# A change to a kernel

A Trainium2 kernel in Tile. Each change is traced through the code before it is run; then its result is given, and at the end why.

## The inputs

From the reference program:

~~~python
D_MODEL = 1024
BATCH = 1
SEQ = 512
DEPTH = 2
DEC_BATCH = 8
DEC_SEQ = 4
PAST_LEN = 256
PAGE_SIZE = 128
HEAD_DIM = 64
N_HEADS = D_MODEL // 128
N_KV_HEADS = max(2, N_HEADS // 4)
Q_PER_KV = N_HEADS // N_KV_HEADS
ATT_WIDTH = N_HEADS * HEAD_DIM
KV_WIDTH = N_KV_HEADS * HEAD_DIM
N_KV_STREAMS = 6
N_CACHED_STREAMS = 4
CMP_LEN = 32
CMP_STRIDE = 16
CMP_HIDDEN = 2 * HEAD_DIM
SEL_BLOCK = 64
SEL_TOPK = 16
N_LOCAL_BLOCKS = 2
WINDOW = 512
Q_BLOCK = 128
FORCED_SCORE = 1e4
POOL_WINDOWS = (2, 4, 8, 16)
N_POOL_GROUPS = 4
POOL_WIDTH = D_MODEL // 4
POOL_GROUP = POOL_WIDTH // N_POOL_GROUPS
POOL_MAX = 16
CONV_WIDTH = 3
CONV_DIM = D_MODEL // 4
D_FF = ((8 * D_MODEL // 3 + 127) // 128) * 128
ROPE_THETA = 10000.0
EPS = 1e-6
IN_SPLITS = (POOL_WIDTH, ATT_WIDTH, N_KV_STREAMS * KV_WIDTH, 3 * N_HEADS, CONV_DIM, CONV_DIM, CONV_DIM, D_MODEL, D_MODEL, D_MODEL)
IN_WIDTH = sum(IN_SPLITS)
kernel_name = 'nsa_pool_conv_hybrid_step'
~~~

The reference program's inputs, by name, type and shape:

~~~text
x_prompt: float32 [1, 512, 1024]
x_sample: float32 [8, 4, 1024]
cache_kv: float32 [2, 20, 128, 4, 2, 64]
cache_win: float32 [2, 8, 256, 2, 2, 64]
state_pool: float32 [2, 8, 15, 256]
state_conv: float32 [2, 8, 2, 256]
state_ffn: float32 [2, 8, 2, 2816]
page_table: int32 [8, 2]
norm_mix: float32 [2, 1024]
w_in: float32 [2, 1024, 5400]
pool_w: float32 [2, 4, 64, 64]
pool_scale: float32 [2, 256]
cmp_pe: float32 [2, 2, 32, 64]
cmp_w1: float32 [2, 2, 2048, 128]
cmp_w2: float32 [2, 2, 128, 64]
conv_w: float32 [2, 3, 256]
w_br_pool: float32 [2, 256, 1024]
w_br_nsa: float32 [2, 512, 1024]
w_br_conv: float32 [2, 256, 1024]
w_out: float32 [2, 1024, 1024]
norm_ffn: float32 [2, 1024]
ffn_up: float32 [2, 1024, 5632]
ffn_conv: float32 [2, 3, 2816]
ffn_down: float32 [2, 2816, 1024]
norm_final: float32 [1024]
~~~

## The kernel

This version passes the check below. Parts that the changes do not touch are left out, as marked.

~~~python
import numpy as np
import concourse.bass as bass
import concourse.tile as tile
from concourse import mybir
F32 = mybir.dt.float32
F32R = mybir.dt.float32r
I32 = mybir.dt.int32
AF = mybir.ActivationFunctionType
OP = mybir.AluOpType
AX = mybir.AxisListType
LABEL = None
L = 2
D = 1024
KT = 8
NP = 512
NS = 8
ND = 4
NT = NP + NS * ND
HF = NT // 2
PAST = 256
DFF = 2816
FT = DFF // 128
NPG = 20
NEG = -1.0e30
EXT = 2 + NP + NS * 6
CBW = NS * 128 + 256 + 16
NBLK = NS * 16 + 32 + 1
CHUNKS = ((0, 4), (4, 8), (8, 12), (12, 16), (16, 19), (19, 22))
O_POOL, O_Q, O_KV, O_NG = 0, 256, 768, 1536
O_CB, O_CC, O_CX = 1560, 1816, 2072
O_GP, O_GN, O_GC = 2328, 3352, 4376
POOLW = (2, 4, 8, 16)
def _cols(spec):
    off, out = 0, {}
    for name, n in spec:
        out[name] = (off, off + n)
        off += n
    return out, off
NM, NM_W = _cols([("g_mix", 16), ("g_ffn", 16), ("g_fin", 8)])
S1, S1_W = _cols([("pscale", 2), ("convw", 6), ("pe", 64), ("st_conv", 32), ("st_pool", 240)])
S2, S2_W = _cols([("ffnw", 66), ("st_ffn", 352)])
CS, CS_W = _cols([("ident", 128), ("causal", 128), ("mcmp", 128), ("gsel", 8), ("invc", 32)])
C1, C1_W = _cols([("cosc", NBLK), ("sinc", NBLK)])
C2, C2_W = _cols([("mext", 128), ("pick", 256)])
Z_TILES = ([O_KV + 0, O_KV + 128, O_KV + 256, O_KV + 512]
# ... lines 46 to 49 left out
def _consts():
    out = [np.zeros((128, w), np.float32) for w in (CS_W, C1_W, C2_W)]
    def put(name, a):
        for c, cols in zip(out, (CS, C1, C2)):
            if name in cols:
                s, e = cols[name]
                c[:a.shape[0], s:e] = a.reshape(a.shape[0], -1)
# ... lines 57 to 60 left out
    pos = np.concatenate([np.arange(NP), np.tile(PAST + np.arange(ND), NS)]).astype(np.float32)
    ang = (pos[None, :] * iv[:, None]).astype(np.float32).astype(np.float64)
    rope = np.stack([np.cos(ang), np.sin(ang) * sg]).astype(np.float32)
    pc = np.concatenate([np.tile(16 * np.arange(16) + 31, NS), 16 * np.arange(32) + 31, [0]]).astype(np.float32)
# ... lines 65 to 79 left out
    pk = np.zeros((32, 2, 128), np.float32)
# ... lines 81 to 90 left out
def pack(inp):
    f = {k: np.asarray(v) for k, v in inp.items()}
    A = np.ascontiguousarray
# ... lines 94 to 100 left out
    def put(l, name, a):
        d, cols = (s1, S1) if name in S1 else (s2, S2)
        s, e = cols[name]
        d[l, :, s:e] = a.reshape(128, e - s)
    def fm(v):
        return v.reshape(-1, 128).T
# ... lines 107 to 109 left out
    for l in range(L):
# ... lines 111 to 117 left out
        put(l, "st_ffn", f["state_ffn"][l].reshape(NS, 2, FT, 128).transpose(3, 2, 0, 1))
    out["norms"], out["sm1"], out["sm2"] = nm, s1, s2
    out["pt"] = A(f["page_table"].reshape(1, 16))
    c = f["cache_kv"]
# ... lines 122 to 132 left out
    for t in Z_TILES:
        if isinstance(t, tuple):
            b = O_Q + t[1] * 64
            m = np.concatenate([wi[:, :, b:b + 64], wi[:, :, b + 256:b + 320]], axis=2)
        else:
            m = wi[:, :, t:t + 128]
        tiles.append(m.reshape(L, KT, 128, 128).transpose(0, 2, 1, 3))
    out["w_in"] = A(np.stack(tiles, axis=1))
    out["w_ng"] = A(wi[:, :, O_NG:O_NG + 24].reshape(L, KT, 128, 24).transpose(0, 2, 1, 3))
    def mt(a):
        k, n = a.shape[1] // 128, a.shape[2] // 128
        return a.reshape(L, k, 128, n, 128).transpose(0, 3, 2, 1, 4)
# ... lines 145 to 148 left out
    out["up"] = A(mt(f["ffn_up"]))
    out["down"] = A(mt(f["ffn_down"]))
    pw = np.zeros((L, 128, 2, 128), np.float32)
    for g in range(4):
# ... lines 153 to 162 left out
OUTS = {
    "yT": (128, KT, NT), "kvT": (L, 4, 128, NT), "wT": (L, 2, 128, NT), "wcK": (L, 128, NS * PAST),
    "wcV": (L, 128, NS * 256), "poP": (L, 2, 128, 15), "poS": (L, 2, 128, NS * 15),
    "co": (L, 128, 2, 18), "fo": (L, 128, FT, 18),
}
def unpack(r):
    y = r["yT"].transpose(2, 1, 0).reshape(NT, D)
    y_p = y[:NP].reshape(1, NP, D)
    y_s = y[NP:].reshape(NS, ND, D)
    kv = r["kvT"].transpose(0, 3, 1, 2).reshape(L, NT, 4, 2, 64)
    kv_p = kv[:, :NP].reshape(L, 1, NP, 4, 2, 64)
    kv_s = kv[:, NP:].reshape(L, NS, ND, 4, 2, 64)
    wn = r["wT"].transpose(0, 3, 1, 2).reshape(L, NT, 2, 2, 64)
    win_p = wn[:, :NP].reshape(L, 1, NP, 2, 2, 64)
    kc = r["wcK"].reshape(L, 2, 64, NS, PAST).transpose(0, 3, 4, 1, 2)
    vc = r["wcV"].reshape(L, 128, NS, 2, 128).transpose(0, 2, 3, 1, 4).reshape(L, NS, PAST, 2, 64)
    win_s = np.concatenate([np.stack([kc, vc], axis=3), wn[:, NP:].reshape(L, NS, ND, 2, 2, 64)], axis=2)
    po_p = r["poP"].transpose(0, 3, 1, 2).reshape(L, 1, 15, 256)
    po_s = r["poS"].reshape(L, 2, 128, NS, 15).transpose(0, 3, 4, 1, 2).reshape(L, NS, 15, 256)
    def st(a, n):
        a = a.transpose(0, 3, 2, 1).reshape(L, 18, n)
        return a[:, :2].reshape(L, 1, 2, n), a[:, 2:].reshape(L, NS, 2, n)
    co_p, co_s = st(r["co"], 256)
    fo_p, fo_s = st(r["fo"], DFF)
    C = np.ascontiguousarray
    return tuple(C(a) for a in (y_p, y_s, kv_p, kv_s, win_p, win_s, po_p, po_s, co_p, co_s, fo_p, fo_s))
class Task:
    def __init__(self, name, evac, w, x, m, pre, mode, stage):
        self.name, self.evac, self.w, self.x, self.m = name, evac, w, x, m
        self.pre, self.mode, self.stage = pre, mode, stage
class Trunk:
    def __init__(self, tc, ins, outs, ctx, slots=47, work=9, fill=1.6, look=3, lag=3, pk=(0, 4), np_=4, nps=2, pm=7):
        self.tc, self.nc, self.i, self.o = tc, tc.nc, ins, outs
        pool = lambda name, **k: ctx.enter_context(tc.tile_pool(name=name, **k))
        self.cp = pool("cp", bufs=1)
        self.wp = pool("wp", bufs=4)
        self.bp = pool("bp", bufs=3)
        self.tp = pool("tp", bufs=slots)
        self.kp = pool("kp", bufs=work)
        self.dp = pool("dp", bufs=1, space=bass.MemoryType.DRAM)
        self.sp = pool("sp", bufs=2)
        self.ps = pool("ps", bufs=1, space=bass.MemoryType.PSUM)
        self.n = 0
        self.pk, self.np_, self.nps, self.pm = pk, np_, nps, pm
        self.fill, self.look, self.lag = fill, look, lag
    def nm(self, p):
        self.n += 1
        return f"{p}{self.n}"
    def T(self, w=NT, dt=F32):
        return self.tp.tile([128, w], dt, tag="T", name=self.nm("t"))
    def W(self, w=NT, dt=F32, tag="W", bufs=None):
        return self.kp.tile([128, w], dt, tag=tag, bufs=bufs, name=self.nm(tag))
    def B(self, w=2592, dt=F32):
        return self.bp.tile([128, w], dt, tag="B", name=self.nm("b"))
    def S(self, w, tag, dt=F32):
        return self.sp.tile([128, w], dt, tag=tag, bufs=1 if w >= 90 and tag not in ("cm", "pg") else 2, name=self.nm(tag))
    def psum(self, tag, bufs):
        return self.ps.tile([128, 512], F32, tag=tag, bufs=bufs, name=self.nm("p" + tag))
    def G(self):
        return self.psum("g", 3)
    def PS(self):
        return self.psum("s", self.nps)
    def PT(self):
        return self.psum("t", 4 - self.nps)
    def PO(self):
        return self.psum("o", 1)
    def c(self, name):
        for t, cols in ((self.cst, CS), (self.cst1, C1), (self.cst2, C2)):
            if name in cols:
                s, e = cols[name]
                return t[:, s:e]
    def sm(self, name):
        t, cols = (self.sm1, S1) if name in S1 else (self.sm2, S2)
        s, e = cols[name]
        return t[:, s:e]
    def load(self, ap, n, m=128):
        raw = self.wp.tile([128, 8, 128], F32, tag="raw", bufs=2, name=self.nm("wr"))
        r = raw.rearrange("p a b -> p (a b)")[:, :n * m].rearrange("p (a b) -> p a b", b=m)
        self.nc.sync.dma_start(r, ap)
        return r
    def weights(self, ap, n, m=128, whole=False, fill=False):
# ... lines 244 to 248 left out
        for k0 in range(0, n, 4):
            k1 = min(n, k0 + 4)
            hi = self.wp.tile([128, 4, 128], F32R, tag="hi", name=self.nm("wh"))
            lo = self.wp.tile([128, 4, 128], F32R, tag="lo", name=self.nm("wl"))
            h = hi.rearrange("p a b -> p (a b)")[:, :(k1 - k0) * m].rearrange("p (a b) -> p a b", b=m)
            w = lo.rearrange("p a b -> p (a b)")[:, :(k1 - k0) * m].rearrange("p (a b) -> p a b", b=m)
            nc.scalar.copy(h, r[:, k0:k1])
            (nc.gpsimd if fill and k0 in self.pk else nc.vector).tensor_sub(w, r[:, k0:k1], h)
            out += [(h[:, k], w[:, k]) for k in range(k1 - k0)]
        return out
    def mm3(self, p, w, x, cs, m, a, b):
        (wh, wl), (xh, xl) = w, x
        self.nc.tensor.matmul(p[:m, :HF], wh, xh[:, cs], start=a, stop=False)
        self.nc.tensor.matmul(p[:m, :HF], wh, xl[:, cs], start=False, stop=False)
        self.nc.tensor.matmul(p[:m, :HF], wl, xh[:, cs], start=False, stop=b)
    def half(self, p, hf, w, x, m):
        cs = slice(hf * HF, hf * HF + HF)
        for k in range(len(w)):
            self.mm3(p, w[k], x[k], cs, m, k == 0, k == len(w) - 1)
            yield 0.354
    def halves(self, ps, fn, m=128):
        for hf in range(2):
            fn(ps[hf][:m, :HF], slice(hf * HF, hf * HF + HF))
    def split(self, src, scale=None, w=NT):
        hi, lo = self.T(w, F32R), self.T(w, F32R)
        if scale is None:
            self.nc.scalar.copy(hi, src)
            self.nc.vector.tensor_sub(lo, src, hi)
        else:
            self.nc.scalar.activation(hi, src, AF.Copy, scale=scale)
            self.nc.vector.scalar_tensor_tensor(lo, src, scale, hi, op0=OP.mult, op1=OP.subtract)
        return hi, lo
    def square_sum(self, x, k, by, add):
        nc = self.nc
        q = self.T() if k == 0 or add is None else self.W()
        if by is nc.scalar:
            nc.scalar.square(q, x)
        else:
            by.tensor_mul(q, x, x)
        if k == 0:
            self.acc, self.side = q, None
        elif add is None:
            self.side = q
        else:
            a = self.side if add is nc.gpsimd and self.side is not None else self.acc
            add.tensor_add(a, a, q)
        if k == KT - 1 and self.side is not None:
            nc.vector.tensor_add(self.acc, self.acc, self.side)
    def rstd_sum(self):
        LABEL and LABEL("rsum")
        nc = self.nc
        p = self.PO()
        for j in range(5):
            t0 = 128 * j if j < 4 else NT - 128
            nc.tensor.matmul(p[:, j:j + 1], self.acc[:, t0:t0 + 128], self.ones[:, 0:1], start=True, stop=True)
        v, y, t = self.S(5, "nv"), self.S(5, "ny"), self.S(5, "nt")
        it = self.S(5, "ni", I32)
        nc.vector.tensor_scalar(v, p[:, 0:5], 1.0 / D, 1e-6, op0=OP.mult, op1=OP.add)
        nc.vector.tensor_scalar(it, v.bitcast(I32), 1, None, op0=OP.logical_shift_right)
        nc.vector.tensor_scalar(y.bitcast(I32), it, -1.0, float(0x5f3759df), op0=OP.mult, op1=OP.add)
        for _ in range(3):
            nc.vector.scalar_tensor_tensor(t, y, -0.5, y, op0=OP.mult, op1=OP.mult)
            nc.vector.tensor_mul(t, t, v)
            nc.vector.scalar_tensor_tensor(y, t, 1.5, y, op0=OP.add, op1=OP.mult)
        self.ry = y
    def rstd_rows(self):
        LABEL and LABEL("rrow")
        nc = self.nc
        out, y = self.T(), self.ry
        p1, p2 = self.PO(), self.PT()
        for j in range(4):
            nc.tensor.transpose(p1[:, 128 * j:128 * j + 128], y[:, j:j + 1].to_broadcast([128, 128]), self.ident)
        nc.tensor.transpose(p2[:, 0:128], y[:, 4:5].to_broadcast([128, 128]), self.ident)
        nc.scalar.copy(out[:, 0:NP], p1)
        nc.scalar.copy(out[:, NP:NT], p2[:, 96:128])
        self.r = out
    def setup(self):
        nc, i = self.nc, self.i
        self.cst = self.cp.tile([128, CS_W], F32, name="cst")
        self.norms = self.cp.tile([128, NM_W], F32, name="norms")
        self.ones = self.cp.tile([128, 2], F32, name="ones")
        self.ptt = self.cp.tile([1, 16], I32, name="ptt")
        self.cst1 = self.cst2 = None
        nc.sync.dma_start(self.norms, i["norms"])
        nc.vector.memset(self.ones, 1.0)
        self.x = [self.T() for _ in range(KT)]
        for k in range(KT):
            nc.sync.dma_start(self.x[k], i["xT"][:, k])
            if k == 1:
                self.ahead(1)
        self.ahead(2)
        nc.sync.dma_start(self.cst, i["cst"])
        nc.sync.dma_start(self.ptt, i["pt"])
        self.ident = self.c("ident")
    def page(self, j):
        return self.nc.sync.value_load(self.ptt[0:1, j:j + 1], min_val=0, max_val=NPG - 1)
    def pages_cmp(self, l):
        nc = self.nc
        cb = [self.B(), self.B()]
        self.cb = [b.rearrange("p (g w) -> p g w", g=2) for b in cb]
    def pages_some(self, l, js):
        nc = self.nc
        for j in js:
            v = self.page(j)
            for st in range(2):
                nc.sync.dma_start(self.cb[st][:, :, 64 * j:64 * j + 64],
                                  self.i["pgA"][l, bass.ds(v, 1), :, st].rearrange("o p g n -> p (o g) n"))
    def sample_kv(self, l, G):
        nc, i, o = self.nc, self.i, self.o
        s, w = self.B(2048), self.B(2048)
        for n in range(8):
            v = self.page(8 * G + n)
            for b, a in ((0, "pgK"), (1024, "pgV")):
                nc.sync.dma_start(s[:, b + 128 * n:b + 128 * n + 128], i[a][l, bass.ds(v, 1)].rearrange("o p n -> p (o n)"))
        g = slice(1024 * G, 1024 * G + 1024)
        for b, a, c in ((0, "winK", "wcK"), (1024, "winV", "wcV")):
            nc.sync.dma_start(w[:, b:b + 1024], i[a][l, :, g])
            nc.sync.dma_start(o[c][l, :, g], w[:, b:b + 1024])
        return s, w
    def z_raw(self, ps):
        z = self.W()
        self.halves(ps, lambda p, cs: self.nc.vector.tensor_mul(z[:, cs], p, self.r[:, cs]))
        return z
    def z_rope(self, ps):
        nc = self.nc
        z, s, t = self.W(), self.W(), self.T()
        self.halves(ps, lambda p, cs: nc.scalar.copy(z[:, cs], p))
        for a, b in ((0, 32), (32, 0), (64, 96), (96, 64)):
            nc.sync.dma_start(s[a:a + 32], z[b:b + 32])
        nc.vector.tensor_mul(t, z, self.cosr)
        nc.gpsimd.tensor_mul(s, s, self.sinr)
        nc.vector.tensor_add(t, t, s)
        return t
    def k_stack(self, kr, off):
        nc = self.nc
        out = []
        for g in range(2):
            a, b = slice(64 * g, 64 * g + 64), slice(64 - 64 * g, 128 - 64 * g)
            k = self.T(off + NP, F32R)
            nc.scalar.copy(k[a, off:], kr[a, 0:NP])
            nc.vector.tensor_sub(k[b, off:], kr[a, 0:NP], k[a, off:])
            out.append(k)
        return out
    def v_stack(self, z):
        LABEL and LABEL("vst")
        nc = self.nc
        p = self.PT()
        for b in range(4):
            nc.tensor.transpose(p[:, 128 * b:128 * b + 128], z[:, 128 * b:128 * b + 128], self.ident)
        p = p.rearrange("p (b g d) -> p b g d", b=4, g=2)
        out = []
        for g in range(2):
            v = self.T(512, F32R).rearrange("p (b n) -> p b n", b=4)
            nc.scalar.copy(v[:, :, 0:64], p[:, :, g])
            nc.vector.tensor_sub(v[:, :, 64:128], p[:, :, g], v[:, :, 0:64])
            out.append(v)
        return out
    def cmp_prompt(self, st, z):
        nc = self.nc
        cb = self.cb[st]
        for g in range(2):
            for par in range(2):
                nc.gpsimd.tensor_copy(cb[64 * par:64 * par + 64, g, NS * 128:NS * 128 + 256],
                                      z[64 * g:64 * g + 64, par:NP:2])
        pe = self.sm("pe").rearrange("p (s g c) -> p s g c", s=2, g=2)
        nc.gpsimd.tensor_copy(cb[:, :, NS * 128 + 256:], pe[:, st])
    def compress(self, st, w):
        LABEL and LABEL("cmp")
        p = self.PS()
        cb = self.cb[st]
        for c in range(16):
            self.nc.tensor.matmul(p[:, :2 * NBLK], w[:, c], cb[:, :, c:c + 8 * (NBLK - 1) + 1:8],
                                  start=c == 0, stop=c == 15)
        return p
    def gelu(self, p):
# ... lines 424 to 426 left out
        W = 2 * NBLK
# ... lines 428 to 432 left out
        nc.scalar.activation(t, u, AF.Tanh, scale=0.7978845608028654)
        nc.vector.scalar_tensor_tensor(u, t, 1.0, h, op0=OP.add, op1=OP.mult)
        return u
    def cmp_k(self, hid):
        LABEL and LABEL("cmpk")
        nc = self.nc
        W = 2 * NBLK
        p1, p2 = self.PS(), self.PS()
# ... lines 441 to 476 left out
    def seq6(a, m0, m1):
        return a[:, 2 + NP:EXT].rearrange("p (s t) -> p s t", s=NS)[:, :, m0:m1]
    @staticmethod
    def seq4(a):
        return a[:, NP:NT].rearrange("p (s t) -> p s t", s=NS)
    def ext_conv(self, e, w):
        nc = self.nc
        y = self.W(EXT)
        n = EXT - 2
        nc.scalar.activation(y[:, 0:n], e[:, 0:n], AF.Copy, scale=w[:, 0:1])
        nc.vector.scalar_tensor_tensor(y[:, 0:n], e[:, 1:n + 1], w[:, 1:2], y[:, 0:n], op0=OP.mult, op1=OP.add)
        nc.vector.scalar_tensor_tensor(y[:, 0:n], e[:, 2:n + 2], w[:, 2:3], y[:, 0:n], op0=OP.mult, op1=OP.add)
        return y
    def ext_prefix(self, e, st):
        nc = self.nc
        nc.gpsimd.memset(e[:, 0:2], 0.0)
        nc.gpsimd.tensor_copy(self.seq6(e, 0, 2), st.rearrange("p (s t) -> p s t", s=NS))
    def ext_last(self, e, o):
        nc = self.nc
        nc.gpsimd.tensor_copy(o[:, 0:2], e[:, NP:NP + 2])
        nc.gpsimd.tensor_copy(o[:, 2:18].rearrange("p (s t) -> p s t", s=NS), self.seq6(e, 4, 6))
    def conv_mix(self, j, zc, zx, zb):
        nc, l = self.nc, self.l
        e = self.W(EXT)
        self.ext_prefix(e, self.sm("st_conv")[:, 16 * j:16 * j + 16])
        nc.gpsimd.tensor_mul(e[:, 2:2 + NP], zc[:, 0:NP], zx[:, 0:NP])
        nc.gpsimd.tensor_mul(self.seq6(e, 2, 6), self.seq4(zc), self.seq4(zx))
        self.ext_last(e, self.coO[:, j])
        y = self.ext_conv(e, self.sm("convw")[:, 3 * j:3 * j + 3])
        o = self.W()
        nc.gpsimd.tensor_mul(o[:, 0:NP], y[:, 0:NP], zb[:, 0:NP])
        nc.gpsimd.tensor_mul(self.seq4(o), self.seq6(y, 0, 4), self.seq4(zb))
        return self.split(o)
    def pool_mix(self, j, ps):
# ... lines 511 to 526 left out
        for step in range(2 if j == 0 else 4):
# ... lines 528 to 535 left out
            if h >= 0:
                P = slice(64 * h, 64 * h + 64)
                W = POOLW[2 * j + h]
# ... lines 539 to 546 left out
    def pool_map(self, j, pd):
        LABEL and LABEL("pmap")
        nc = self.nc
        hi, lo = self.T(NT, F32R), self.T(NT, F32R)
        sc = self.sm("pscale")[:, j:j + 1]
        for hf in range(2):
            cs = slice(hf * HF, hf * HF + HF)
            p = self.PS()
            nc.tensor.matmul(p[:, :HF], self.pw[:, j], pd[:, cs], start=True, stop=True)
            nc.scalar.activation(hi[:, cs], p[:, :HF], AF.Copy, scale=sc)
            nc.vector.scalar_tensor_tensor(lo[:, cs], p[:, :HF], sc, hi[:, cs], op0=OP.mult, op1=OP.subtract)
        self.yp[j] = (hi, lo)
    def nsa_gates(self, ps):
        nc = self.nc
        z = self.W()
        self.halves(ps, lambda p, cs: nc.vector.tensor_mul(z[0:24, cs], p, self.r[0:24, cs]), 24)
        nc.scalar.activation(z[0:24], z[0:24], AF.Tanh, scale=0.5)
        nc.vector.tensor_scalar(z[0:24], z[0:24], 0.5, 0.5, op0=OP.mult, op1=OP.add)
        return z
    def nsa_rows(self, z):
        LABEL and LABEL("nrow")
        nc = self.nc
        p = self.PT()
        for i in range(4):
            nc.tensor.transpose(p[:, 24 * i:24 * i + 24], z[0:24, 128 * i:128 * i + 128], self.ident[0:24, 0:24])
        nc.tensor.transpose(p[0:32, 96:120], z[0:24, NP:NT], self.ident[0:24, 0:24])
        self.gate = self.S(96, "gate").rearrange("p (i b h) -> p i b h", i=4, b=3)
        nc.vector.tensor_copy(self.gate, p[:, 0:96].rearrange("p (i b h) -> p i b h", i=4, b=3))
        gt = self.S(24, "gt")
        nc.vector.tensor_copy(gt[0:32], p[0:32, 96:120])
        self.gt32 = gt
    def nsa_sample(self):
        LABEL and LABEL("nsmp")
        nc, gt = self.nc, self.gt32
        p = self.PT()
        for G in range(2):
            nc.tensor.matmul(p[:, 24 * G:24 * G + 24], self.c("pick")[0:32, 128 * G:128 * G + 128], gt[0:32],
                             start=True, stop=True)
        t = self.S(48, "gq").rearrange("p (a h) -> p a h", h=8)
        nc.vector.tensor_mul(t, p[:, 0:48].rearrange("p (a h) -> p a h", h=8),
                             self.c("gsel")[:, None, :].to_broadcast([128, 6, 8]))
        self.gs = self.S(6, "gs")
        nc.vector.reduce_sum(self.gs, t, axis=AX.X)
    def sample_prep(self):
        LABEL and LABEL("smpp")
        nc = self.nc
        q = self.T(256)
        self.qbd = q.rearrange("p (s g r t) -> p s g r t", s=NS, g=2, r=4)
        nc.gpsimd.memset(q, 0.0)
        for g in range(2):
            a = slice(64 * g, 64 * g + 64)
            for r in range(4):
                nc.gpsimd.tensor_scalar(self.qbd[a, :, g, r], self.seq4(self.q[r][a]), 0.125, None, op0=OP.mult)
# ... lines 600 to 623 left out
        pm = self.W(512)
# ... lines 625 to 651 left out
        pt, p2 = self.W(512), self.W(256)
# ... lines 653 to 688 left out
    def head_rows(self, h, kk, i):
        LABEL and LABEL("hs")
        nc = self.nc
        kd = (self.ksel, self.kwin)[kk][h["g"]]
        def scores(c0, n):
            p = self.PS()
            for u, q in enumerate(h["q"]):
                nc.tensor.matmul(p[:, :n], q[:, 128 * i:128 * i + 128], kd[:, c0:c0 + n], start=u == 0, stop=u == 1)
            return p
# ... lines 698 to 707 left out
        p, c0, m = pr[-1]
        nc.vector.tensor_add(p[:, c0 + m - 128:c0 + m], p[:, c0 + m - 128:c0 + m], self.c("causal"))
        for u, (p, c0, m) in enumerate(pr):
# ... lines 711 to 715 left out
        for u, (p, c0, m) in enumerate(pr):
# ... lines 717 to 739 left out
    def head_cmp(self, h):
# ... lines 741 to 751 left out
        nc.vector.tensor_mul(lc, lc, self.gate[:, :, 0, h["hd"]])
        nc.vector.tensor_tensor(cm3, cm3, bc(lc), op=OP.mult)
    def head_cmp_turn(self, h):
        LABEL and LABEL("hct")
        nc = self.nc
        p = self.PT()
        for i in range(4):
            nc.tensor.transpose(p[0:32, 128 * i:128 * i + 128], h["cm3"][:, i], self.ident)
        c = self.W(512, F32R, "C", 1)
        nc.scalar.copy(c[0:32], p[0:32])
        nc.vector.tensor_sub(c[32:64], p[0:32], c[0:32])
        h["c"] = c
    def head_out(self, h, kk):
        LABEL and LABEL("ho")
        nc, g, r = self.nc, h["g"], h["r"]
        if kk == 0:
            o = h["o"] = self.PO()
            nc.tensor.matmul(o, self.vc[0:64, g], h["c"][0:64], start=True, stop=False)
        o, v, pt = h["o"], (self.vsel, self.vwin)[kk][g], h["t", kk]
        for j in (3, 2, 1, 0):
            w = 128 * (4 - j)
            for u, c0 in enumerate((640 * j, 2048 - 512 * j)):
                nc.tensor.matmul(o[:, 128 * j:512], v[:, j], pt[:, c0:c0 + w], start=False,
                                 stop=kk == 1 and j == 0 and u == 1)
        if kk == 1:
            a = slice(64 * g, 64 * g + 64)
            t = self.W(512)
            nc.scalar.copy(t[0:64], o[64:128])
            nc.vector.tensor_add(h["y"][a, 0:NP], o[0:64], t[0:64])
            if g == 1:
                self.yn[r] = self.split(h["y"])
    def attention(self, l):
        nc, i = self.nc, self.i
        hid = []
        for st in range(2):
            w = self.B(2048).rearrange("p (c n) -> p c n", c=16)
            nc.sync.dma_start(w, i["cw1"][l, st])
            yield 6.0
            p = self.compress(st, w)
            hid.append(self.gelu(p))
        yield 2.0
        self.cmp_k(hid[0])
# ... lines 794 to 798 left out
        for G in range(2):
            yield from self.sample_attn(G)
            if G == 0:
                self.kv.append(self.sample_kv(l, 1))
                yield 2.0
        units = [(n, kk, b) for n in range(8) for kk in range(2) for b in range(4)]
        heads = {0: self.head_q(0)}
        lag = self.lag
        for u in range(len(units) + lag + 3):
            if u < len(units):
                n, kk, b = units[u]
                self.head_rows(heads[n], kk, b)
                if kk == 1 and b == 1 and n < 7:
                    heads[n + 1] = self.head_q(n + 1)
                if kk == 0 and b == 3:
                    self.head_cmp(heads[n])
                yield self.fill / 2
            if 0 <= u - lag < len(units):
                n, kk, b = units[u - lag]
                self.head_turn(heads[n], kk, b)
                yield self.fill / 2
            if 0 <= u - lag - 2 < len(units):
                n, kk, b = units[u - lag - 2]
                if (kk, b) == (0, 3):
                    self.head_cmp_turn(heads[n])
                    yield self.fill / 2
            for d, k1 in ((lag + 4, 0), (lag + 1, 1)):
                if 0 <= u - d < len(units) and units[u - d][1:] == (k1, 3):
                    self.head_out(heads[units[u - d][0]], k1)
    def tasks(self, l):
        nc, i = self.nc, self.i
        T = []
        h = lambda: self.h
        def add(name, evac, w, x=h, m=128, pre=None, mode=None, stage="rest"):
            T.append(Task(f"{name}.{l}", evac, w, x, m, pre, mode, stage))
        def zt(m):
            return (i["w_in"][l, m], 8)
        def store(name, j, t):
            nc.sync.dma_start(self.o[name][l, j], t)
        def begin():
            self.l = l
            self.kc_tables = None
            self.sm1, self.cst1, self.cst2 = self.T(S1_W), self.T(C1_W), self.T(C2_W)
            for t, a in ((self.sm1, i["sm1"][l]), (self.cst1, i["cst1"]), (self.cst2, i["cst2"])):
                nc.sync.dma_start(t, a)
            self.pw = self.T(256).rearrange("p (a b) -> p a b", a=2)
            nc.sync.dma_start(self.pw, i["poolw"][l])
            self.w2 = self.T(384).rearrange("p (a b) -> p a b", a=3)
            nc.sync.dma_start(self.w2, i["cw2"][l])
            self.E = self.T(256).rearrange("p (s e) -> p s e", s=NS)
            self.Ev = self.T(256).rearrange("p (s e) -> p s e", s=NS)
            nc.gpsimd.memset(self.E, 0.0)
            nc.gpsimd.memset(self.Ev, 0.0)
# ... lines 852 to 858 left out
            for t, u in ((self.cosr, 0), (self.sinr, 1)):
                nc.sync.dma_start(t, i["rope"][u])
            self.pages_cmp(l)
        def raw_kv(j):
            def evac(ps):
                if j == 0:
                    nc.gpsimd.tensor_mul(self.cosr, self.cosr, self.r)
                    nc.gpsimd.tensor_mul(self.sinr, self.sinr, self.r)
                z = self.z_raw(ps)
                store("kvT", j, z)
                self.cmp_prompt(j, z)
            return evac
        add("zkc", raw_kv(0), zt(0), pre=begin, mode="norm", stage="z")
        add("zvc", raw_kv(1), zt(1), stage="z")
        pages = lambda a: lambda: self.pages_some(l, range(a, min(a + 3, 16)))
        def rope_k(name, out, j, off, e0):
            def evac(ps):
                z = self.z_rope(ps)
                store(out, j, z)
                setattr(self, name, self.k_stack(z, off))
                nc.gpsimd.tensor_copy(self.E[:, :, e0:e0 + 4], self.seq4(z))
            return evac
        add("zks", rope_k("ksel", "kvT", 2, 32, 16), zt(2), pre=pages(0), stage="z")
        add("zkw", rope_k("kwin", "wT", 0, 0, 20), zt(3), pre=pages(3), stage="z")
        def rope_q(r):
            def evac(ps):
                self.q[r] = self.z_rope(ps)
            return evac
        for r in range(4):
            add("zq", rope_q(r), zt(4 + r), pre=pages(6 + 3 * r), stage="z")
        def raw_v(name, out, j, e0):
            def evac(ps):
                z = self.z_raw(ps)
                store(out, j, z)
                nc.gpsimd.tensor_copy(self.Ev[:, :, e0:e0 + 4], self.seq4(z))
                self.later(1, lambda: setattr(self, name, self.v_stack(z)))
            return evac
        add("zvs", raw_v("vsel", "kvT", 3, 16), zt(8), stage="z")
        add("zvw", raw_v("vwin", "wT", 1, 20), zt(9), stage="z")
        def gates(ps):
            z = self.nsa_gates(ps)
            self.later(2, lambda: self.nsa_rows(z))
            self.later(3, self.nsa_sample)
        add("zng", gates, (i["w_ng"][l], 8), m=24, stage="z")
        def conv(j, nme):
            def evac(ps):
                self.zz[nme] = self.z_raw(ps)
                if nme == "b":
                    self.yc[j] = self.conv_mix(j, self.zz["c"], self.zz["x"], self.zz["b"])
                    if j == 1:
                        nc.sync.dma_start(self.o["co"][l], self.coO)
            return evac
        for j in range(2):
            for u, nme in enumerate("cxb"):
                add("zconv", conv(j, nme), zt(10 + 3 * j + u), stage="z" if j == 0 and u == 0 else "fill")
        def gate(key, m):
            def evac(ps):
                t = self.T() if self.mg[m] is None else self.W()
                self.halves(ps, lambda p, cs: nc.vector.tensor_mul(t[:, cs], p, self.r[:, cs]))
                nc.scalar.activation(t, t, AF.Tanh, scale=0.5)
                self.gt[key, m] = t
            return evac
        def branch(key, m):
            def evac(ps):
                t = self.gt.pop((key, m))
                self.halves(ps, lambda p, cs: nc.vector.scalar_tensor_tensor(t[:, cs], t[:, cs], 1.0, p,
                                                                             op0=OP.add, op1=OP.mult))
                if self.mg[m] is None:
                    self.mg[m] = t
                elif key == "n":
                    nc.vector.tensor_add(t, self.mg[m], t)
                    self.mg[m] = self.split(t, 0.5)
                else:
                    nc.gpsimd.tensor_add(self.mg[m], self.mg[m], t)
            return evac
        def pair(key, z0, k0, x, m0=0, m1=8):
            for m in range(m0, m1):
                add("gate", gate(key, m), zt(z0 + m), stage="fill")
                add("branch", branch(key, m), (i["br_a"][l, m, :, k0:k0 + 2], 2), x=x, stage="fill")
        pair("c", 18, 0, lambda: self.yc, 0, 6)
        def pool(j):
            def evac(ps):
                pd = self.pool_mix(j, ps)
                self.later(self.pm, lambda: self.pool_map(j, pd))
            return evac
        for j in range(2):
            add("zpool", pool(j), zt(16 + j), stage="fill")
        pair("c", 18, 0, lambda: self.yc, 6, 8)
        pair("p", 26, 2, lambda: self.yp)
        yn = lambda: self.yn
        add("gate", gate("n", 0), zt(34), stage="fill")
        add("gate", gate("n", 1), zt(35), stage="fill")
        def x_back():
            self.x = [self.T() for _ in range(KT)]
            for k in range(KT):
                nc.sync.dma_start(self.x[k], i["xT"][:, k] if l == 0 else self.xs[:, k])
        for m in range(8):
            add("branch", branch("n", m), (i["br_n"][l, m], 4), x=yn, pre=x_back if m == 7 else None)
            if m < 6:
                add("gate", gate("n", m + 2), zt(34 + m + 2))
        def update(m, gname):
            def evac(ps):
                self.halves(ps, lambda p, cs: nc.vector.tensor_add(self.x[m][:, cs], self.x[m][:, cs], p))
                if gname is not None:
                    self.norm_tile(m, l, gname)
            return evac
        for m in range(8):
            add("out", update(m, "g_ffn"), (i["w_out"][l, m], 8), x=lambda: self.mg, mode="k" if m == 0 else None)
        def begin_ffn():
            self.f = [None] * FT
            self.sm2 = self.T(S2_W)
            nc.sync.dma_start(self.sm2, i["sm2"][l])
            self.foO = self.T(18 * FT).rearrange("p (k n) -> p k n", k=FT)
        def up_a(m):
            def evac(ps):
                e = self.W(EXT)
                self.ext_prefix(e, self.sm("st_ffn")[:, 16 * m:16 * m + 16])
                q = NP - HF
                nc.vector.tensor_mul(e[:, 2:2 + HF], ps[0][:, :HF], self.r[:, 0:HF])
                nc.vector.tensor_mul(e[:, 2 + HF:2 + NP], ps[1][:, :q], self.r[:, HF:NP])
                nc.vector.tensor_mul(self.seq6(e, 2, 6), ps[1][:, q:HF].rearrange("p (s t) -> p s t", s=NS),
                                     self.seq4(self.r))
                self.ext_last(e, self.foO[:, m])
                y = self.ext_conv(e, self.sm("ffnw")[:, 3 * m:3 * m + 3])
                t = self.W(EXT)
                n = EXT - 2
                nc.scalar.activation(t[:, :n], y[:, :n], AF.Tanh, scale=0.5)
                nc.vector.scalar_tensor_tensor(t[:, :n], t[:, :n], 1.0, y[:, :n], op0=OP.add, op1=OP.mult)
                self.f[m] = t
            return evac
        def up_b(m):
            def evac(ps):
                z, t, f = self.W(), self.f[m], self.W()
                self.halves(ps, lambda p, cs: nc.vector.scalar_tensor_tensor(z[:, cs], p, 0.5, self.r[:, cs],
                                                                             op0=OP.mult, op1=OP.mult))
                nc.gpsimd.tensor_mul(f[:, 0:NP], t[:, 0:NP], z[:, 0:NP])
                nc.gpsimd.tensor_mul(self.seq4(f), self.seq6(t, 0, 4), self.seq4(z))
                self.f[m] = self.split(f)
                if m == FT - 1:
                    nc.sync.dma_start(self.o["fo"][l], self.foO)
            return evac
        def ups(c):
            for m in range(*CHUNKS[c]):
                add("upa", up_a(m), (i["up"][l, m], 8), pre=begin_ffn if m == 0 else None, mode="norm" if m == 0 else None)
                add("upb", up_b(m), (i["up"][l, FT + m], 8))
        def downs(c):
            k0, k1 = CHUNKS[c]
            gname = None if c < len(CHUNKS) - 1 else "g_mix" if l + 1 < L else "g_fin"
            for m in range(8):
                add("down", update(m, gname), (i["down"][l, m, :, k0:k1], k1 - k0), x=lambda: self.f[k0:k1])
        ups(0)
        for c in range(len(CHUNKS)):
            if c + 1 < len(CHUNKS):
                ups(c + 1)
            downs(c)
        return T
    def norm_tile(self, k, l, gname):
        nc = self.nc
        x = self.x[k]
        if k == 0:
            self.h = [None] * KT
        if gname != "g_fin":
            o = {"g_in": 0, "g_mix": 8 * l + 8, "g_ffn": 16 + 8 * l}[gname] + k
            g = self.norms[:, o:o + 1]
            hi, lo = self.T(NT, F32R), self.T(NT, F32R)
            nc.scalar.activation(hi, x, AF.Copy, scale=g)
            nc.vector.scalar_tensor_tensor(lo, x, g, hi, op0=OP.mult, op1=OP.subtract)
            self.h[k] = (hi, lo)
        if gname == "g_mix":
            if k == 0:
                self.xs = self.dp.tile([128, KT, NT], F32, name="xs")
            nc.sync.dma_start(self.xs[:, k], x)
        if gname != "g_in":
            self.square_sum(x, k, nc.scalar, nc.gpsimd if k < KT - 1 else nc.vector)
        else:
            side = k in (2, 5)
            self.square_sum(x, k, nc.gpsimd if side else nc.scalar, (None if k == 2 else nc.gpsimd) if side else nc.vector)
    def final(self):
        nc = self.nc
        self.rstd_sum()
        self.rstd_rows()
        for k in range(KT):
            t = self.W()
            nc.vector.scalar_tensor_tensor(t, self.x[k], self.norms[:, 32 + k:33 + k], self.r, op0=OP.mult, op1=OP.mult)
            nc.sync.dma_start(self.o["yT"][:, k], t)
    def later(self, n, fn):
        self.wait.append([n, fn])
    def tick(self):
        for w in self.wait:
            w[0] -= 1
        due, self.wait = [w for w in self.wait if w[0] <= 0], [w for w in self.wait if w[0] > 0]
        for _, fn in due:
            fn()
    def ahead(self, n):
        while self.nxt < min(len(self.tl), n):
            t = self.tl[self.nxt]
            self.got[self.nxt] = self.weights(*t.w, t.m, fill=t.stage == "fill" or self.nxt in (1,))
            self.nxt += 1
    def take(self, n):
        self.ahead(n + 1 + self.look)
        return self.got.pop(n)
    def emit(self):
        n = 0
        while n < len(self.tl):
            t = self.tl[n]
            yield True, n, 0.0
            LABEL and LABEL(t.name)
            w = self.take(n)
            if t.pre:
                t.pre()
            x = t.x()
            if t.mode is None:
                ps = []
                for hf in range(2):
                    p = self.G()
                    for us in self.half(p, hf, w, x, t.m):
                        yield False, n, us
                        LABEL and LABEL(t.name)
                    self.tick()
                    LABEL and LABEL(t.name)
                    ps.append(p)
                t.evac(ps)
                n += 1
                continue
            if t.mode == "k":
                ps = [self.PS(), self.PS()]
                self.outer(ps, w, x, range(len(w)), t.m)
                self.tick()
                LABEL and LABEL(t.name)
                t.evac(ps)
                n += 1
                continue
            u, v = self.tl[n + 1:n + 3]
            ps, w2 = [self.G(), self.G()], self.take(n + 1)
            qs = [self.PS(), self.PS()]
            for ks in (range(KT - 1), range(KT - 1, KT)):
                self.outer(ps, w, x, ks, t.m)
                self.outer(qs, w2, x, ks, u.m)
            self.tick()
            self.rstd_sum()
            w3, rs = self.take(n + 2), [self.G(), self.PT()]
            for hf in range(2):
                LABEL and LABEL(v.name)
                for _ in self.half(rs[hf], hf, w3, x, v.m):
                    pass
                if hf == 0:
                    self.rstd_rows()
            for a, p in ((t, ps), (u, qs), (v, rs)):
                if a.pre and a is not t:
                    a.pre()
                a.evac(p)
            n += 3
    def outer(self, ps, w, x, ks, m):
        for k in ks:
            for hf in range(2):
                self.mm3(ps[hf], w[k], x[k], slice(hf * HF, hf * HF + HF), m, k == 0, k == len(w) - 1)
    def pump(self, us, stage):
        us += self.debt
        while us > 0:
            if self.peek is None:
                self.peek = next(self.gen, None)
                if self.peek is None:
                    break
            new, n, d = self.peek
            if new and self.tl[n].stage != stage:
                break
            self.peek = None
            us -= d
        self.debt = min(us, 0.0)
    def run(self):
        with self.tc.manual_schedule(engines={mybir.EngineType.PE}):
            self.wait, self.got, self.nxt, self.peek, self.debt = [], {}, 0, None, 0.0
            self.tl = [t for l in range(L) for t in self.tasks(l)]
            self.setup()
            for k in range(KT):
                self.norm_tile(k, 0, "g_in")
            self.gen = self.emit()
            for l in range(L):
                self.pump(1e9, "z")
                self.debt = 0.0
                for us in self.attention(l):
                    self.pump(us, "fill")
                for st in ("fill", "rest"):
                    self.debt = 0.0
                    self.pump(1e9, st)
                self.debt = 0.0
            LABEL and LABEL("final")
            self.final()
def build(tc, ins, outs, **kw):
    from contextlib import ExitStack
    with ExitStack() as ctx:
        Trunk(tc, ins, outs, ctx, **kw).run()
def kernel(**inputs):
    import concourse.bacc as bacc
    from concourse.bass_utils import run_bass_kernel_spmd
    arrays = pack(inputs)
    nc = bacc.Bacc("TRN2", target_bir_lowering=False, num_devices=1)
    ins = {k: nc.dram_tensor(k, v.shape, mybir.dt.from_np(v.dtype), kind="ExternalInput").ap()
           for k, v in arrays.items()}
    outs = {k: nc.dram_tensor(k, s, F32, kind="ExternalOutput").ap() for k, s in OUTS.items()}
    with tile.TileContext(nc) as tc:
        build(tc, ins, outs)
    r = run_bass_kernel_spmd(nc, [arrays], core_ids=[0])
    return unpack(r.results[0])
~~~

## The check

Each version is built for the chip and then run in the instruction-level simulator with its race detector on. The run must end, and the outputs must be finite and agree with the reference within bounds. A version can fail by a data race, a semaphore race, a deadlock, NaN or inf, wrong values, a read of memory that it has not written, or a refusal by the build. The simulator fills memory that was never written with NaN and refuses most reads of bytes that still belong to an earlier tile. Tile gives a tile its slot at its first write; tiles of one tag take their slots in the order in which the code first writes them, while other ready work may be reordered; a deadlock over slots is found when the kernel is built. The race detector takes semaphore waits and drains, with what follows from them, as order. Queue order serves between TensorE's matmuls and transposes, except in the row-tile case below; on another engine it does not order a compute instruction's write after an earlier compute instruction's read, whatever the distance. It also counts as data races, when nothing orders them, two engines on one PSUM bank and 32-partition quadrant, reads included; two matmuls from different row tiles of one tiling mode into one bank and quadrant; and two Pool instructions in which different Q7 cores both read or both write the same 16 partitions, the cores being counted from each operand's start partition. A wait on an engine's compute instruction covers its earlier compute instructions. Most reads of SBUF or PSUM bytes last written under another tensor's name are refused, padding included.

## Change 1, to the kernel above

~~~diff
--- before.py
+++ after.py
@@ -187,11 +187,11 @@
     C = np.ascontiguousarray
     return tuple(C(a) for a in (y_p, y_s, kv_p, kv_s, win_p, win_s, po_p, po_s, co_p, co_s, fo_p, fo_s))
 class Task:
-    def __init__(self, name, evac, w, x, m, pre, mode, stage):
+    def __init__(self, name, evac, w, x, m, pre, mode, stage, halves):
         self.name, self.evac, self.w, self.x, self.m = name, evac, w, x, m
-        self.pre, self.mode, self.stage = pre, mode, stage
+        self.pre, self.mode, self.stage, self.halves = pre, mode, stage, halves
 class Trunk:
-    def __init__(self, tc, ins, outs, ctx, slots=47, work=9, fill=1.6, look=3, lag=3, pk=(0, 4), np_=4, nps=2, pm=7):
+    def __init__(self, tc, ins, outs, ctx, slots=47, work=9, fill=1.6, look=3, lag=3, pk=(0, 4), np_=4, nps=2, pm=7, by_pool=(1, 3, 5)):
         self.tc, self.nc, self.i, self.o = tc, tc.nc, ins, outs
         pool = lambda name, **k: ctx.enter_context(tc.tile_pool(name=name, **k))
         self.cp = pool("cp", bufs=1)
@@ -203,6 +203,7 @@
         self.sp = pool("sp", bufs=2)
         self.ps = pool("ps", bufs=1, space=bass.MemoryType.PSUM)
         self.n = 0
+        self.by_pool = by_pool
         self.pk, self.np_, self.nps, self.pm = pk, np_, nps, pm
         self.fill, self.look, self.lag = fill, look, lag
     def nm(self, p):
@@ -294,34 +295,35 @@
             add.tensor_add(a, a, q)
         if k == KT - 1 and self.side is not None:
             nc.vector.tensor_add(self.acc, self.acc, self.side)
-    def rstd_sum(self):
+    def rstd_sum(self, acc, c0=0, n=NT):
         LABEL and LABEL("rsum")
         nc = self.nc
         p = self.PO()
-        for j in range(5):
-            t0 = 128 * j if j < 4 else NT - 128
-            nc.tensor.matmul(p[:, j:j + 1], self.acc[:, t0:t0 + 128], self.ones[:, 0:1], start=True, stop=True)
-        v, y, t = self.S(5, "nv"), self.S(5, "ny"), self.S(5, "nt")
-        it = self.S(5, "ni", I32)
-        nc.vector.tensor_scalar(v, p[:, 0:5], 1.0 / D, 1e-6, op0=OP.mult, op1=OP.add)
+        nb = -(-n // 128)
+        for j in range(nb):
+            t0 = c0 + min(128 * j, n - 128)
+            nc.tensor.matmul(p[:, j:j + 1], acc[:, t0:t0 + 128], self.ones[:, 0:1], start=True, stop=True)
+        v, y, t = self.S(nb, "nv"), self.S(nb, "ny"), self.S(nb, "nt")
+        it = self.S(nb, "ni", I32)
+        nc.vector.tensor_scalar(v, p[:, 0:nb], 1.0 / D, 1e-6, op0=OP.mult, op1=OP.add)
         nc.vector.tensor_scalar(it, v.bitcast(I32), 1, None, op0=OP.logical_shift_right)
         nc.vector.tensor_scalar(y.bitcast(I32), it, -1.0, float(0x5f3759df), op0=OP.mult, op1=OP.add)
         for _ in range(3):
             nc.vector.scalar_tensor_tensor(t, y, -0.5, y, op0=OP.mult, op1=OP.mult)
             nc.vector.tensor_mul(t, t, v)
             nc.vector.scalar_tensor_tensor(y, t, 1.5, y, op0=OP.add, op1=OP.mult)
-        self.ry = y
-    def rstd_rows(self):
+        return y
+    def rstd_rows(self, y, out, n=NT):
         LABEL and LABEL("rrow")
         nc = self.nc
-        out, y = self.T(), self.ry
-        p1, p2 = self.PO(), self.PT()
-        for j in range(4):
-            nc.tensor.transpose(p1[:, 128 * j:128 * j + 128], y[:, j:j + 1].to_broadcast([128, 128]), self.ident)
-        nc.tensor.transpose(p2[:, 0:128], y[:, 4:5].to_broadcast([128, 128]), self.ident)
-        nc.scalar.copy(out[:, 0:NP], p1)
-        nc.scalar.copy(out[:, NP:NT], p2[:, 96:128])
-        self.r = out
+        nb = -(-n // 128)
+        f, p = n // 128, self.PO()
+        q = p[:, 128 * f:] if f < 4 else self.PT()
+        for j in range(nb):
+            nc.tensor.transpose(p[:, 128 * j:128 * j + 128] if j < f else q[:, 0:128],
+                                y[:, j:j + 1].to_broadcast([128, 128]), self.ident)
+        nc.scalar.copy(out[:, 0:128 * f], p[:, 0:128 * f])
+        nc.scalar.copy(out[:, 128 * f:n], q[:, 128 * (f + 1) - n:128])
     def setup(self):
         nc, i = self.nc, self.i
         self.cst = self.cp.tile([128, CS_W], F32, name="cst")
@@ -829,8 +831,8 @@
         nc, i = self.nc, self.i
         T = []
         h = lambda: self.h
-        def add(name, evac, w, x=h, m=128, pre=None, mode=None, stage="rest"):
-            T.append(Task(f"{name}.{l}", evac, w, x, m, pre, mode, stage))
+        def add(name, evac, w, x=h, m=128, pre=None, mode=None, stage="rest", halves=(0, 1)):
+            T.append(Task(f"{name}.{l}", evac, w, x, m, pre, mode, stage, halves))
         def zt(m):
             return (i["w_in"][l, m], 8)
         def store(name, j, t):
@@ -1001,9 +1003,22 @@
             for m in range(*CHUNKS[c]):
                 add("upa", up_a(m), (i["up"][l, m], 8), pre=begin_ffn if m == 0 else None, mode="norm" if m == 0 else None)
                 add("upb", up_b(m), (i["up"][l, FT + m], 8))
+        def last(m, hf):
+            def evac(ps):
+                self.final_tile(m, hf, ps[0])
+                if m == KT - 1 and hf == 0:
+                    acc = self.acc
+                    self.later(3, lambda: self.final_sum(0, acc))
+                    self.later(6, lambda: self.final_rows(0))
+            return evac
         def downs(c):
             k0, k1 = CHUNKS[c]
-            gname = None if c < len(CHUNKS) - 1 else "g_mix" if l + 1 < L else "g_fin"
+            if c == len(CHUNKS) - 1 and l == L - 1:
+                for hf in range(2):
+                    for m in range(8):
+                        add("down", last(m, hf), (i["down"][l, m, :, k0:k1], k1 - k0), x=lambda: self.f[k0:k1], halves=(hf,))
+                return
+            gname = "g_mix" if c == len(CHUNKS) - 1 else None
             for m in range(8):
                 add("down", update(m, gname), (i["down"][l, m, :, k0:k1], k1 - k0), x=lambda: self.f[k0:k1])
         ups(0)
@@ -1017,7 +1032,7 @@
         x = self.x[k]
         if k == 0:
             self.h = [None] * KT
-        if gname != "g_fin":
+        if True:
             o = {"g_in": 0, "g_mix": 8 * l + 8, "g_ffn": 16 + 8 * l}[gname] + k
             g = self.norms[:, o:o + 1]
             hi, lo = self.T(NT, F32R), self.T(NT, F32R)
@@ -1033,14 +1048,36 @@
         else:
             side = k in (2, 5)
             self.square_sum(x, k, nc.gpsimd if side else nc.scalar, (None if k == 2 else nc.gpsimd) if side else nc.vector)
-    def final(self):
-        nc = self.nc
-        self.rstd_sum()
-        self.rstd_rows()
-        for k in range(KT):
-            t = self.W()
-            nc.vector.scalar_tensor_tensor(t, self.x[k], self.norms[:, 32 + k:33 + k], self.r, op0=OP.mult, op1=OP.mult)
-            nc.sync.dma_start(self.o["yT"][:, k], t)
+    def final_tile(self, m, hf, p):
+        nc = self.nc
+        cs = slice(hf * HF, hf * HF + HF)
+        nc.vector.tensor_add(self.x[m][:, cs], self.x[m][:, cs], p[:, :HF])
+        x = self.x[m][:, cs]
+        q = self.T() if m == 0 else self.W()
+        nc.scalar.square(q[:, cs], x)
+        if m == 0:
+            self.acc = q
+        else:
+            eng = nc.vector if hf == 1 and m > 5 else nc.gpsimd
+            eng.tensor_add(self.acc[:, cs], self.acc[:, cs], q[:, cs])
+        if m in self.by_pool:
+            nc.scalar.activation(x, x, AF.Copy, scale=self.norms[:, 32 + m:33 + m])
+    def final_sum(self, hf, acc):
+        self.ry = self.rstd_sum(acc, hf * HF, HF)
+    def final_rows(self, hf):
+        nc = self.nc
+        cs = slice(hf * HF, hf * HF + HF)
+        r = self.W()
+        self.rstd_rows(self.ry, r, HF)
+        for k0 in range(0, KT, 2):
+            t = self.W().rearrange("p (k n) -> p k n", k=2)
+            for k in (k0, k0 + 1):
+                if k in self.by_pool:
+                    nc.gpsimd.tensor_mul(t[:, k - k0], self.x[k][:, cs], r[:, :HF])
+                else:
+                    nc.vector.scalar_tensor_tensor(t[:, k - k0], self.x[k][:, cs], self.norms[:, 32 + k:33 + k], r[:, :HF],
+                                                   op0=OP.mult, op1=OP.mult)
+            nc.sync.dma_start(self.o["yT"][:, k0:k0 + 2, cs], t)
     def later(self, n, fn):
         self.wait.append([n, fn])
     def tick(self):
@@ -1069,7 +1106,7 @@
             x = t.x()
             if t.mode is None:
                 ps = []
-                for hf in range(2):
+                for hf in t.halves:
                     p = self.G()
                     for us in self.half(p, hf, w, x, t.m):
                         yield False, n, us
@@ -1095,14 +1132,15 @@
                 self.outer(ps, w, x, ks, t.m)
                 self.outer(qs, w2, x, ks, u.m)
             self.tick()
-            self.rstd_sum()
+            y = self.rstd_sum(self.acc)
             w3, rs = self.take(n + 2), [self.G(), self.PT()]
             for hf in range(2):
                 LABEL and LABEL(v.name)
                 for _ in self.half(rs[hf], hf, w3, x, v.m):
                     pass
                 if hf == 0:
-                    self.rstd_rows()
+                    self.r = self.T()
+                    self.rstd_rows(y, self.r)
             for a, p in ((t, ps), (u, qs), (v, rs)):
                 if a.pre and a is not t:
                     a.pre()
@@ -1143,7 +1181,8 @@
                     self.pump(1e9, st)
                 self.debt = 0.0
             LABEL and LABEL("final")
-            self.final()
+            self.final_sum(1, self.acc)
+            self.final_rows(1)
 def build(tc, ins, outs, **kw):
     from contextlib import ExitStack
     with ExitStack() as ctx:
~~~

### Trace

1. The diff, hunk by hunk.
   - `Task` gains `halves`. The constructor of `Trunk` gains `by_pool=(1, 3, 5)`.
   - `rstd_sum(acc, c0, n)` takes an accumulator and a column range. It touches PSUM tag "o" and the small tags nv, ny, nt, ni, now of width `nb`, and it returns `y`.
   - `rstd_rows(y, out, n)` writes a tile that the caller gives. It uses tag "o", and tag "t" only when `f == 4`.
   - `add` passes `halves` on.
   - `downs(5)` of layer 1 becomes 16 one-half tasks with evac `last(m, hf)`, and `final_sum(0)` and `final_rows(0)` are queued through `later`.
   - `norm_tile` loses its `g_fin` test.
   - `final` gives way to `final_tile`, `final_sum` and `final_rows`, which use tags T, W and "o" and write `yT`.
   - `emit` loops over `t.halves`, its norm branch passes `y` and `self.r`, and `run` ends with `final_sum(1, self.acc)` and `final_rows(1)`.

2. `rstd_sum` with numbers. NT = 512 + 32 = 544 and HF = 272.
   - For n = 544, nb = 5 and `t0 = min(128*j, 416)` gives 0, 128, 256, 384, 416. The old code gave the same, with NT - 128 = 416 last.
   - For n = 272, nb = 3 and the offsets are c0 + 0, 128, 144. With c0 = 0 the reads end at column 272; with c0 = 272 they start at 272, 400, 416 and end at 544. No read leaves the half.
   - The three matmuls write `p[:, 0:3]`, each with start and stop on its own column. A later `start=True` clears written-bits only, and nothing is accumulated on top, so the earlier columns keep their data, as the Trainium skill's PSUM page states.
   - `tensor_scalar(v, p[:, 0:nb], ...)` reads exactly the three written columns, and v, y, t and it are three wide and wholly written before they are read.

3. `rstd_rows` with n = 272. f = 2, and `q = p[:, 256:]` stays in the same bank.
   - j = 0 and 1 go to `p[:, 0:128]` and `p[:, 128:256]`; j = 2 goes to `q[:, 0:128]`, that is p columns 256 to 383.
   - Does the tail pick the right tokens? Block 2 covers half-columns 144 to 271. The slice `q[:, 128*3 - 272:128]` is 112:128, which is 144 + 112 = 256 to 271. It is copied into `out[:, 256:272]`, so the tail agrees.
   - For n = 544, f = 4, q is a "t" tile, and the slice begins at 640 - 544 = 96, the old constant. `out[:, 0:512]` and `out[:, 512:544]` are as before.
   - `y[:, j:j + 1]` goes up to j = nb - 1, inside the returned tile. ScalarE reads PSUM here, which is legal.

4. The norm branch of `emit`. `self.r = self.T()` is called before `rstd_rows`, but a slot is taken at first write, which is still the first `scalar.copy` in `rstd_rows`. Could an evac between see the unwritten new r? Between the assignment and the copies there is no tick and no evac: the loop runs `half(rs[1], ...)` and then the evacs. The "t" order is also unchanged: `rs[1]` is created earlier but first written after the row transposes.

5. The one-half tasks. `for hf in t.halves` with `(1,)` allocates one G bank and runs `half(p, 1, ...)`, which reads `xh[:, 272:544]` into `p[:128, :272]`. `t.evac(ps)` has one element, and `last` uses `ps[0]`. Other tasks default to `(0, 1)` and index both. The `Task` attribute named `halves` does not hide `Trunk.halves`, since they are different classes. The closures `k0, k1` belong to that call of `downs`: 19 and 22, so n = 3 weights and `self.f[19:22]`. Those f tiles must now last over both passes; they are referenced by both, so their release follows the last matmul.

6. Weights. Each task has k0 = 0 only, one hi and one lo tile, with `bufs=4`. `take(n)` prefetches up to n + 3, so n, n+1, n+2, n+3 are live: four. Tile n+3 reuses the slot of n-1, whose matmuls precede on TensorE. No wait there points forward.

7. `final_tile`, first trip (m = 0, hf = 0). VectorE adds PSUM into `self.x[0][:, 0:272]`; q is a T tile, ScalarE squares into `q[:, 0:272]`, and `self.acc = q`. Trip m = 4: q is a W tile, and Pool adds `acc[:, 0:272]` and `q[:, 0:272]`, all SBUF, so Pool touches no PSUM. Last trip (m = 7, hf = 1): VectorE adds on 272:544. The unwritten other half of each q must as a rule not be read; every access of q and acc carries `cs`, and step 2 bounds the matmul reads.

8. In-place scaling for m in 1, 3, 5: `activation(x, x, AF.Copy, scale=norms[:, 32+m])` comes after `square` has read x, so the sum uses unscaled values. `square` followed by a write of the same bytes is a write after read on ScalarE; queue order would not serve, but both are tile accesses that Tile records and orders itself. `final_rows` multiplies those by r alone, and m = 0, 2, 4, 6, 7 by the norm column and r. Is a tile scaled twice? hf 0 scales columns 0:272 and hf 1 scales 272:544, disjoint, so each element gets g once. NM puts g_fin at 32 to 39.

9. The `later` timing. After hf 0, m = 7's evac, the ticks come one per task. The third is in hf 1, m = 2: `final_sum(0, acc)` with the captured acc, though `self.acc` was replaced at hf 1, m = 0. The sixth is in m = 5: `final_rows(0)` reads `self.ry` from that sum. Two tasks remain, so both have fired before `final_sum(1)` overwrites `self.ry`. At that moment all eight hf 0 columns of x are final, since they were written before m = 7's evac ended.

10. W slots and deadlock. At m = 5 the first-write order is q of m = 1 to 4, then r, four t tiles, then q of m = 5, 6, 7, over 9 slots. r waits for transposes placed on TensorE before task 6's matmuls; those transposes wait for y, which waits for the hf 0 sum, all earlier. The t tiles free by their DMA, and q frees by the add. x[5]'s hf 1 add, even if ordered behind `final_rows(0)`'s reads, waits only for work earlier on TensorE. G banks number three: m = 6's or m = 7's bank waits for reads of m = 3 or 4, which depend on nothing later. The chain has no way back.

11. "o" has one bank: the sum's p is released by the read into v, and then the row tile takes it. Attention, its other visible user through `head_out`, has finished by layer 1's "rest".

12. T slots. At the last downs, x holds 8, the f splits of chunk 5 hold 6, and foO, sm2 and r at most 3; two accumulators are added against 47. The 16 h tiles were last read by `ups(5)`. The peak is earlier and unchanged.

13. Output. `t` is a 544-wide W tile seen as 2 x 272; `t[:, k - k0]` is filled for both k, by Pool or VectorE, before the DMA. `yT[:, k0:k0+2, cs]` has shape 128 x 2 x 272, matching. k0 = 0, 2, 4, 6 and two halves cover 8 x 544.

14. `norm_tile` with `if True`: `update` now passes only "g_ffn", "g_mix" or None, so the lookup cannot meet "g_fin". "g_mix" comes only from layer 0's chunk 5, since layer 1's returns early.

15. Left-out bodies (attention parts, head functions, `weights`, `begin`) are not judged; no printed call to the changed helpers is stale. The riskiest new access is `final_rows(0)`, issued in the middle of hf 1 on half-scaled x; it is closed by `cs = slice(hf * HF, hf * HF + HF)` together with the captured `acc`. The forecast is a pass.

Verdict before the run: it passes the check (chance of passing: 90 in 100).

### Result

The version passed the check.

## Why change 1 passed

A near version read memory that it had not written, or went out of bounds:

~~~text
RuntimeError: Attempt to read data for sbuf tensor t3752_22606 (id: 2736) accessed memory that's potentially conflicting with
  - t3403_20361 (line 213, 
~~~

From that version to this one:

~~~diff
--- before.py
+++ after.py
@@ -296,5 +296,5 @@
         if k == KT - 1 and self.side is not None:
             nc.vector.tensor_add(self.acc, self.acc, self.side)
-    def rstd_sum(self, c0=0, n=NT):
+    def rstd_sum(self, acc, c0=0, n=NT):
         LABEL and LABEL("rsum")
         nc = self.nc
@@ -303,5 +303,5 @@
         for j in range(nb):
             t0 = c0 + min(128 * j, n - 128)
-            nc.tensor.matmul(p[:, j:j + 1], self.acc[:, t0:t0 + 128], self.ones[:, 0:1], start=True, stop=True)
+            nc.tensor.matmul(p[:, j:j + 1], acc[:, t0:t0 + 128], self.ones[:, 0:1], start=True, stop=True)
         v, y, t = self.S(nb, "nv"), self.S(nb, "ny"), self.S(nb, "nt")
         it = self.S(nb, "ni", I32)
@@ -1008,5 +1008,6 @@
                 self.final_tile(m, hf, ps[0])
                 if m == KT - 1 and hf == 0:
-                    self.later(3, lambda: self.final_sum(0))
+                    acc = self.acc
+                    self.later(3, lambda: self.final_sum(0, acc))
                     self.later(6, lambda: self.final_rows(0))
             return evac
@@ -1062,6 +1063,6 @@
         if m in self.by_pool:
             nc.scalar.activation(x, x, AF.Copy, scale=self.norms[:, 32 + m:33 + m])
-    def final_sum(self, hf):
-        self.ry = self.rstd_sum(hf * HF, HF)
+    def final_sum(self, hf, acc):
+        self.ry = self.rstd_sum(acc, hf * HF, HF)
     def final_rows(self, hf):
         nc = self.nc
@@ -1132,5 +1133,5 @@
                 self.outer(qs, w2, x, ks, u.m)
             self.tick()
-            y = self.rstd_sum()
+            y = self.rstd_sum(self.acc)
             w3, rs = self.take(n + 2), [self.G(), self.PT()]
             for hf in range(2):
@@ -1181,5 +1182,5 @@
                 self.debt = 0.0
             LABEL and LABEL("final")
-            self.final_sum(1)
+            self.final_sum(1, self.acc)
             self.final_rows(1)
 def build(tc, ins, outs, **kw):
~~~

The easiest place to break is the sum of the first half, because it runs late. `last(7, 0)` queues it with `later(3, ...)`. The ticks of second-half tasks m = 0, 1 and 2 count it down, so it runs before m = 2's evac. By then `final_tile(0, 1, ...)` has executed `self.acc = q` with a new T tile, of which the second half writes only columns 272 to 543.

`acc = self.acc`, taken in m = 7's first-half evac, keeps the tile whose columns 0 to 271 hold the first half's squares. `final_sum(0, acc)` hands that tile to the matmuls, which start at 0, 128 and 144 and end at 272.

The near version read `self.acc` when the sum ran, so it read columns 0 to 271 of the new tile. Its message fits: the tile read and the earlier one it conflicts with both carry the `t` names that `T()` gives. That t3752 is the second accumulator is likely; the message does not name the reading instruction. The deciding rule is the check's: most reads of bytes that still belong to an earlier tile are refused. The second-half sum needs no captured copy, since `self.final_sum(1, self.acc)` runs before anything replaces that tile again.

On a chip. No chip run of this version is shown, and a pass in the simulator leaves that open.

The trace in hindsight. The forecast was right. Step 9 decided it: the third tick falls in second-half task m = 2, after `self.acc` was replaced at m = 0, and the sum uses "the captured acc". Step 7 adds that every access of q and acc carries `cs`, and step 2 bounds the reads at 272. The near version's failure confirms exactly this hazard. The pass settles, for the simulator, the slot order of step 10, the in-place scaling of step 8 and the uneven last block of step 3. Steps 11 and 12 lean partly on left-out attention and `begin` lines for their tag counts.

To carry over. When a change defers a callback with `later`, find the task in which it runs and check whether any attribute it reads, such as `self.acc`, is rebound before then; a value captured at queueing time keeps the intended tile.
